# Mixer B lead-in: the rotary turns of the first nine pieces are shared out anew between GpSimd and VectorE, and the turned values are handled earlier

A Trainium2 kernel in raw Bass, reviewed for correctness before it was run.

## The reference

~~~python
import math
import jax, jax.numpy as jnp
from jax import lax
import numpy as np
D_MODEL = 1024
BATCH = 1
SEQ = 1024
DEPTH = 2
DEC_BATCH = 8
DEC_SEQ = 1
PAST_LEN = 4096
PAGE_SIZE = 128
HEAD_DIM = 64
ROT_DIM = HEAD_DIM // 4
ROPE_THETA = 500000.0
DILATED_GROUPS = ((128, 1), (512, 4), (2048, 16))
N_GROUPS_A = len(DILATED_GROUPS)
N_HEADS_A = D_MODEL // HEAD_DIM
N_HEADS_B = D_MODEL // HEAD_DIM
N_KV_HEADS_B = 2
GQA_B = N_HEADS_B // N_KV_HEADS_B
WINDOW_B = 128
BLOCK_B = 128
D_FF = 2816
CONV_W = 3
N_MIXERS = 2
N_LAYERS_A = (DEPTH + 1) // 2
N_LAYERS_B = DEPTH // 2
ALPHA = (2.0 * DEPTH) ** 0.25
BETA = (8.0 * DEPTH) ** -0.25
LN_EPS = 1e-5
NEG_INF = -1e30
SCALE = 1.0 / math.sqrt(HEAD_DIM)
kernel_name = "hybrid_dilated_swa_sink_convffn_step"
def rope(x, pos):
    half = ROT_DIM // 2
    inv_freq = ROPE_THETA ** (-jnp.arange(half, dtype=jnp.float32) * 2.0 / ROT_DIM)
    ang = pos.astype(jnp.float32)[:, None] * inv_freq[None, :]
    ang = ang.reshape((ang.shape[0],) + (1,) * (x.ndim - 3) + (half,))
    cos, sin = jnp.cos(ang), jnp.sin(ang)
    x1, x2, rest = x[..., :half], x[..., half:ROT_DIM], x[..., ROT_DIM:]
    return jnp.concatenate([(x1 * cos - x2 * sin).astype(x.dtype),
                            (x2 * cos + x1 * sin).astype(x.dtype), rest], axis=-1)
def layer_norm(x, g, b):
    xf = x.astype(jnp.float32)
    mu = xf.mean(-1, keepdims=True)
    var = jnp.square(xf - mu).mean(-1, keepdims=True)
    return ((xf - mu) * lax.rsqrt(var + LN_EPS) * g + b).astype(x.dtype)
def band_pair(xb):
    prev = jnp.concatenate([jnp.zeros_like(xb[:, :1]), xb[:, :-1]], axis=1)
    return jnp.concatenate([prev, xb], axis=2)
def masked_softmax_lse(s, mask):
    s = jnp.where(mask, s, NEG_INF)
    m = s.max(axis=-1, keepdims=True)
    e = jnp.exp(s - m)
    den = e.sum(axis=-1, keepdims=True)
    return e / den, (m + jnp.log(den))[..., 0]
def sink_softmax(s, mask, sinks):
    sink = sinks.astype(jnp.float32).reshape((1, N_KV_HEADS_B, GQA_B) + (1,) * (s.ndim - 3))
    s = jnp.where(mask, s, NEG_INF)
    m = jnp.maximum(s.max(axis=-1, keepdims=True), sink)
    e = jnp.exp(s - m)
    return e / (e.sum(axis=-1, keepdims=True) + jnp.exp(sink - m))
def merge_by_denominator(outs, lses):
    o = jnp.stack(outs)
    w = jax.nn.softmax(jnp.stack(lses), axis=0)
    return jnp.sum(w[..., None] * o, axis=0)
def a_project(x, pos, w_qkv):
    B, T, _ = x.shape
    qkv = (x @ w_qkv).reshape(B, T, N_GROUPS_A, 3, N_HEADS_A, HEAD_DIM)
    return rope(qkv[:, :, :, 0], pos), rope(qkv[:, :, :, 1], pos), qkv[:, :, :, 2]
def dilated_band_attention(q, k, v, win, dil):
    B, S, H, Dh = q.shape
    band = win // dil
    L = S // dil
    nb = -(-L // band)
    Lp = nb * band
    def to_classes(t):
        t = t.reshape(B, L, dil, H, Dh).transpose(0, 2, 1, 3, 4).reshape(B * dil, L, H, Dh)
        return jnp.pad(t, ((0, 0), (0, Lp - L), (0, 0), (0, 0))).reshape(B * dil, nb, band, H, Dh)
    qb = to_classes(q)
    kk = band_pair(to_classes(k))
    vv = band_pair(to_classes(v))
    s = jnp.einsum('nbqhd,nbphd->nhbqp', qb, kk).astype(jnp.float32) * SCALE
    i = jnp.arange(band)[:, None]
    p = jnp.arange(2 * band)[None, :]
    dist = band + i - p
    blk = jnp.arange(nb)[:, None, None]
    mask = (dist >= 0) & (dist <= band) & ((blk > 0) | (p >= band))
    probs, lse = masked_softmax_lse(s, mask)
    o = jnp.einsum('nhbqp,nbphd->nbqhd', probs, vv)
    o = o.reshape(B, dil, Lp, H, Dh)[:, :, :L].transpose(0, 2, 1, 3, 4).reshape(B, S, H, Dh)
    lse = lse.transpose(0, 2, 3, 1).reshape(B, dil, Lp, H)[:, :, :L].transpose(0, 2, 1, 3).reshape(B, S, H)
    return o, lse
def mixer_a_prompt(x, pos, w_qkv, w_o):
    B, S, _ = x.shape
    q, k, v = a_project(x, pos, w_qkv)
    outs, lses, states = [], [], []
    for g, (win, dil) in enumerate(DILATED_GROUPS):
        o, lse = dilated_band_attention(q[:, :, g], k[:, :, g], v[:, :, g], win, dil)
        outs.append(o)
        lses.append(lse)
        keep = min(win, S)
        states.append(jnp.stack([k[:, S - keep:, g], v[:, S - keep:, g]], axis=1))
    y = merge_by_denominator(outs, lses).astype(x.dtype).reshape(B, S, N_HEADS_A * HEAD_DIM) @ w_o
    return y, states
def mixer_a_sample(x, pos, bufs, w_qkv, w_o):
    B, T, _ = x.shape
    q, k, v = a_project(x, pos, w_qkv)
    outs, lses, states = [], [], []
    for g, (win, dil) in enumerate(DILATED_GROUPS):
        buf = bufs[g]
        L = buf.shape[2]
        new_st = jnp.concatenate([buf[:, :, T:], jnp.stack([k[:, :, g], v[:, :, g]], axis=1)], axis=2)
        idx = L + jnp.arange(T)[:, None] - dil * jnp.arange(win // dil + 1)[None, :]
        valid = idx >= 0
        in_head = (idx < T)[None, None, :, :, None, None]
        g_head = buf[:, :, jnp.clip(idx, 0, T - 1)]
        g_tail = new_st[:, :, jnp.clip(idx - T, 0, L - 1)]
        kvg = jnp.where(in_head, g_head, g_tail)
        s = jnp.einsum('bthd,btkhd->bhtk', q[:, :, g], kvg[:, 0]).astype(jnp.float32) * SCALE
        probs, lse = masked_softmax_lse(s, valid[None, None])
        outs.append(jnp.einsum('bhtk,btkhd->bthd', probs, kvg[:, 1]))
        lses.append(lse.transpose(0, 2, 1))
        states.append(new_st)
    y = merge_by_denominator(outs, lses).astype(x.dtype).reshape(B, T, N_HEADS_A * HEAD_DIM) @ w_o
    return y, states
def b_project(x, pos, w_qkv, b_qkv):
    B, T, _ = x.shape
    qkv = x @ w_qkv + b_qkv
    nq = N_HEADS_B * HEAD_DIM
    nkv = N_KV_HEADS_B * HEAD_DIM
    q = rope(qkv[..., :nq].reshape(B, T, N_KV_HEADS_B, GQA_B, HEAD_DIM), pos)
    k = rope(qkv[..., nq:nq + nkv].reshape(B, T, N_KV_HEADS_B, HEAD_DIM), pos)
    v = qkv[..., nq + nkv:].reshape(B, T, N_KV_HEADS_B, HEAD_DIM)
    return q, k, v
def mixer_b_prompt(x, pos, w_qkv, b_qkv, sinks, w_o, b_o):
    B, S, _ = x.shape
    q, k, v = b_project(x, pos, w_qkv, b_qkv)
    nb = S // BLOCK_B
    qb = q.reshape(B, nb, BLOCK_B, N_KV_HEADS_B, GQA_B, HEAD_DIM)
    kk = band_pair(k.reshape(B, nb, BLOCK_B, N_KV_HEADS_B, HEAD_DIM))
    vv = band_pair(v.reshape(B, nb, BLOCK_B, N_KV_HEADS_B, HEAD_DIM))
    s = jnp.einsum('bnqhgd,bnphd->bhgnqp', qb, kk).astype(jnp.float32) * SCALE
    i = jnp.arange(BLOCK_B)[:, None]
    p = jnp.arange(2 * BLOCK_B)[None, :]
    dist = BLOCK_B + i - p
    blk = jnp.arange(nb)[:, None, None]
    mask = (dist >= 0) & (dist < WINDOW_B) & ((blk > 0) | (p >= BLOCK_B))
    probs = sink_softmax(s, mask, sinks)
    o = jnp.einsum('bhgnqp,bnphd->bnqhgd', probs, vv).astype(x.dtype).reshape(B, S, N_HEADS_B * HEAD_DIM)
    keep = min(WINDOW_B, S)
    return o @ w_o + b_o, jnp.stack([k[:, S - keep:], v[:, S - keep:]], axis=1)
def mixer_b_sample(x, pos, buf, w_qkv, b_qkv, sinks, w_o, b_o):
    B, T, _ = x.shape
    q, k, v = b_project(x, pos, w_qkv, b_qkv)
    L = buf.shape[2]
    kf = jnp.concatenate([buf[:, 0], k], axis=1)
    vf = jnp.concatenate([buf[:, 1], v], axis=1)
    s = jnp.einsum('bthgd,brhd->bhgtr', q, kf).astype(jnp.float32) * SCALE
    dist = L + jnp.arange(T)[:, None] - jnp.arange(L + T)[None, :]
    mask = (dist >= 0) & (dist < WINDOW_B)
    probs = sink_softmax(s, mask, sinks)
    o = jnp.einsum('bhgtr,brhd->bthgd', probs, vf).astype(x.dtype).reshape(B, T, N_HEADS_B * HEAD_DIM)
    return o @ w_o + b_o, jnp.stack([kf[:, T:], vf[:, T:]], axis=1)
def conv_ffn(x, prev, w_up, conv_w, conv_b, w_down):
    T = x.shape[1]
    gu = x @ w_up
    g, u = gu[..., :D_FF], gu[..., D_FF:]
    gfull = jnp.concatenate([prev.astype(g.dtype), g], axis=1)
    gc = conv_b + sum(conv_w[j] * gfull[:, j:j + T] for j in range(CONV_W))
    return (jax.nn.silu(gc) * u) @ w_down, gfull[:, T:]
def setup_inputs(seed: int = 0) -> dict:
    key = jax.random.key(seed)
    ks = jax.random.split(key, 24)
    f32 = jnp.float32
    def nrm(k, shape, scale):
        return jax.random.normal(k, shape, f32) * scale
    x_prompt = nrm(ks[0], (BATCH, SEQ, D_MODEL), 1.0)
    x_sample = nrm(ks[1], (DEC_BATCH, DEC_SEQ, D_MODEL), 1.0)
    cache_a1 = nrm(ks[2], (N_LAYERS_A, DEC_BATCH, 2, min(DILATED_GROUPS[0][0], PAST_LEN), N_HEADS_A, HEAD_DIM), 1.0)
    cache_a2 = nrm(ks[3], (N_LAYERS_A, DEC_BATCH, 2, min(DILATED_GROUPS[1][0], PAST_LEN), N_HEADS_A, HEAD_DIM), 1.0)
    cache_a3 = nrm(ks[4], (N_LAYERS_A, DEC_BATCH, 2, min(DILATED_GROUPS[2][0], PAST_LEN), N_HEADS_A, HEAD_DIM), 1.0)
    cache_b = nrm(ks[5], (N_LAYERS_B, DEC_BATCH, 2, min(WINDOW_B, PAST_LEN), N_KV_HEADS_B, HEAD_DIM), 1.0)
    state_ffn = nrm(ks[6], (DEPTH, DEC_BATCH, CONV_W - 1, D_FF), 1.0)
    wa = nrm(ks[7], (N_LAYERS_A, D_MODEL, N_GROUPS_A, 3, N_HEADS_A * HEAD_DIM), D_MODEL ** -0.5)
    w_qkv_a = (wa * jnp.array([1.0, 1.0, BETA], f32)[:, None]).reshape(N_LAYERS_A, D_MODEL, -1)
    w_o_a = nrm(ks[8], (N_LAYERS_A, N_HEADS_A * HEAD_DIM, D_MODEL), (N_HEADS_A * HEAD_DIM) ** -0.5 * BETA)
    col_scale_b = jnp.concatenate([jnp.ones(((N_HEADS_B + N_KV_HEADS_B) * HEAD_DIM,), f32),
                                   jnp.full((N_KV_HEADS_B * HEAD_DIM,), BETA, f32)])
    w_qkv_b = nrm(ks[9], (N_LAYERS_B, D_MODEL, (N_HEADS_B + 2 * N_KV_HEADS_B) * HEAD_DIM), D_MODEL ** -0.5) * col_scale_b
    b_qkv_b = nrm(ks[10], (N_LAYERS_B, (N_HEADS_B + 2 * N_KV_HEADS_B) * HEAD_DIM), 0.02)
    sinks_b = nrm(ks[11], (N_LAYERS_B, N_HEADS_B), 0.5)
    w_o_b = nrm(ks[12], (N_LAYERS_B, N_HEADS_B * HEAD_DIM, D_MODEL), (N_HEADS_B * HEAD_DIM) ** -0.5 * BETA)
    b_o_b = nrm(ks[13], (N_LAYERS_B, D_MODEL), 0.02)
    w_up = nrm(ks[14], (DEPTH, D_MODEL, 2 * D_FF), D_MODEL ** -0.5)
    conv_w = nrm(ks[15], (DEPTH, CONV_W, D_FF), 0.5)
    conv_b = nrm(ks[16], (DEPTH, D_FF), 0.02)
    w_down = nrm(ks[17], (DEPTH, D_FF, D_MODEL), D_FF ** -0.5 * BETA)
    ln_g = 1.0 + nrm(ks[18], (DEPTH, 2, D_MODEL), 0.02)
    ln_b = nrm(ks[19], (DEPTH, 2, D_MODEL), 0.02)
    return {"x_prompt": x_prompt, "x_sample": x_sample,
            "cache_a1": cache_a1, "cache_a2": cache_a2, "cache_a3": cache_a3,
            "cache_b": cache_b, "state_ffn": state_ffn,
            "w_qkv_a": w_qkv_a, "w_o_a": w_o_a,
            "w_qkv_b": w_qkv_b, "b_qkv_b": b_qkv_b, "sinks_b": sinks_b, "w_o_b": w_o_b, "b_o_b": b_o_b,
            "w_up": w_up, "conv_w": conv_w, "conv_b": conv_b, "w_down": w_down,
            "ln_g": ln_g, "ln_b": ln_b}
def reference(x_prompt, x_sample, cache_a1, cache_a2, cache_a3, cache_b, state_ffn,
              w_qkv_a, w_o_a, w_qkv_b, b_qkv_b, sinks_b, w_o_b, b_o_b,
              w_up, conv_w, conv_b, w_down, ln_g, ln_b):
    caches_a = (cache_a1, cache_a2, cache_a3)
    pos_p = jnp.arange(x_prompt.shape[1], dtype=jnp.int32)
    pos_s = PAST_LEN + jnp.arange(x_sample.shape[1], dtype=jnp.int32)
    xp, xs = x_prompt, x_sample
    new_a_p = [[] for _ in range(N_GROUPS_A)]
    new_a_s = [[] for _ in range(N_GROUPS_A)]
    new_b_p, new_b_s, new_f_p, new_f_s = [], [], [], []
    for i in range(DEPTH):
        j = i // N_MIXERS
        if i % N_MIXERS == 0:
            hp, st_p = mixer_a_prompt(xp, pos_p, w_qkv_a[j], w_o_a[j])
            hs, st_s = mixer_a_sample(xs, pos_s, [c[j] for c in caches_a], w_qkv_a[j], w_o_a[j])
            for g in range(N_GROUPS_A):
                new_a_p[g].append(st_p[g])
                new_a_s[g].append(st_s[g])
        else:
            hp, st_p = mixer_b_prompt(xp, pos_p, w_qkv_b[j], b_qkv_b[j], sinks_b[j], w_o_b[j], b_o_b[j])
            hs, st_s = mixer_b_sample(xs, pos_s, cache_b[j], w_qkv_b[j], b_qkv_b[j], sinks_b[j], w_o_b[j], b_o_b[j])
            new_b_p.append(st_p)
            new_b_s.append(st_s)
        xp = layer_norm(ALPHA * xp + hp, ln_g[i, 0], ln_b[i, 0])
        xs = layer_norm(ALPHA * xs + hs, ln_g[i, 0], ln_b[i, 0])
        zeros_prev = jnp.zeros((xp.shape[0], CONV_W - 1, D_FF), xp.dtype)
        fp, sp = conv_ffn(xp, zeros_prev, w_up[i], conv_w[i], conv_b[i], w_down[i])
        fs, ss = conv_ffn(xs, state_ffn[i], w_up[i], conv_w[i], conv_b[i], w_down[i])
        new_f_p.append(sp)
        new_f_s.append(ss)
        xp = layer_norm(ALPHA * xp + fp, ln_g[i, 1], ln_b[i, 1])
        xs = layer_norm(ALPHA * xs + fs, ln_g[i, 1], ln_b[i, 1])
    return (xp, xs,
            jnp.stack(new_a_p[0]), jnp.stack(new_a_s[0]),
            jnp.stack(new_a_p[1]), jnp.stack(new_a_s[1]),
            jnp.stack(new_a_p[2]), jnp.stack(new_a_s[2]),
            jnp.stack(new_b_p), jnp.stack(new_b_s),
            jnp.stack(new_f_p), jnp.stack(new_f_s))
_drawn_inputs = setup_inputs
def setup_inputs(seed=0):
    import zlib
    import numpy as np
    out = dict(_drawn_inputs(seed))
    spreads = {}
    factors = {'sinks_b': 25.268, 'b_o_b': 3.823, 'conv_b': 8.0}
    for name, (base, spread) in spreads.items():
        noise = np.random.default_rng([zlib.crc32(name.encode()), seed]).standard_normal(out[name].shape)
        drawn = base * np.exp(spread * noise) if base else spread * noise
        out[name] = __import__('jax').numpy.asarray(drawn.astype(out[name].dtype))
    for name, factor in factors.items():
        out[name] = (out[name] * factor).astype(out[name].dtype)
    return out
~~~

## The kernel before

This version passed the check below.

Parts that the change does not touch are left out, as marked.

~~~python
import math
from contextlib import ExitStack
import numpy as np
import concourse.bass as bass
from concourse import mybir
F32 = mybir.dt.float32
F32R = mybir.dt.float32r
ALU = mybir.AluOpType
ACT = mybir.ActivationFunctionType
AX_X = mybir.AxisListType.X
P = 128
D = 1024
SEQ = 1024
NS = 8
T = SEQ + NS
PAST = 4096
HD = 64
NH = D // HD
ROT = HD // 4
THETA = 500000.0
GROUPS = ((128, 1), (512, 4), (2048, 16))
NG = len(GROUPS)
DIL = [d for _, d in GROUPS]
NKV_B = 2
GQA_B = NH // NKV_B
DFF = 2816
ALPHA = (2.0 * 2) ** 0.25
LN_EPS = 1e-5
SCALE = 1.0 / math.sqrt(HD)
BIG = 1e30
KT = D // P
PAIRS = NH // 2
QT = SEQ // P
FT = DFF // P
CHUNKS = ((0, 352), (352, 352), (704, T - 704))
NCH = len(CHUNKS)
CW = 352
KEYS = 128
# ... lines 39 to 48 left out
def semaphore(nc, name, sems):
    sems.append(nc.alloc_semaphore(name))
# ... lines 51 to 83 left out
SUPER = QT // 2
CHUNKS_AT = ((0, 1, 2), (3, 4), (5, 6), (7, 8))
SPLIT_AT = {0: 1, 1: 2, 3: 3}
TURNED_AT = ((0,), (1, 2), (3, 4), (5,))
# ... lines 88 to 95 left out
def mixer_a(nc, x_hi, x_lo, dram, s_roll):
    ctx = ExitStack()
    sems = []
    with ctx:
        def sb(name, shape, dt=F32):
            return ctx.enter_context(nc.sbuf_tensor("a_" + name, shape, dt))
        def ps(name):
            return ctx.enter_context(nc.psum_tensor("a_" + name, [P, 512], F32))
        def sem(name):
            return semaphore(nc, "a_" + name, sems)
# ... lines 106 to 134 left out
        with ExitStack() as lent:
            def sb_lent(name, shape):
                return lent.enter_context(nc.sbuf_tensor("a_" + name, shape, F32R))
# ... lines 138 to 163 left out
        RD = len(ring)
# ... lines 165 to 184 left out
        NI = PAIRS * NG
        NB = NI * 3
        NU = NI * SUPER
# ... lines 188 to 310 left out
        def _(act):
            def split_w(b):
                act.wait_ge(w_in[b % 2], 16 * (b // 2 + 1))
                need(act, s_gemm, 3 * (b - 1))
                act.copy(w_hi[:, b % 2], raw[:, b % 2]).then_inc(s_whi, 1)
            split_w(0)
            for i in range(KT):
                act.wait_ge(x_in[i], 16)
                act.copy(x_hi[:, i, :], o[:, (i % 6) // NG, i % NG, :]).then_inc(s_xhi, 1)
            def copy_stats(q):
                need(act, s_sttr, q)
                need(act, s_stout, 16 * (q - 1))
                act.copy(stT[:, :], x_bank[0:96, 0:P]).then_inc(s_stcp, 1)
            def weigh(q):
                need(act, s_dd, q)
# ... lines 326 to 348 left out
            def high_probs(u):
                need(act, s_pv, 2 * u)
                for j in range(2):
                    c0 = 2 * first_key(u, j)
                    need(act, s_ptr, 2 * u + j + 1)
                    act.copy(pt_hi[:, j, c0:], pt_bank[j][:, c0:]).then_inc(s_pthi, 1)
            def high_v(u, i, s):
                need(act, s_vtr, 2 * i + s + 1)
                need(act, s_pv, 2 * (u - 1))
                act.copy(v_hi[:, 4 * s:4 * s + 4, :].rearrange("p a b -> p (a b)"), x_bank[:, :]).then_inc(s_vhi, 1)
            def high_turned(i1, r):
                g1 = i1 % NG
# ... lines 361 to 366 left out
                act.copy(class_tiles(kq_hi[i1 % 2][:, r // 3, :], g1)[:, :, a:b],
                         class_major(qp[:, r % 2, 0:n], g1)).then_inc(s_kqhi, 1)
            def evacuate(i1, c):
                g1 = i1 % NG
# ... lines 371 to 379 left out
                if c < 3:
                    act.copy(ev[:, c % 2, 0:width], bank[:, 0:width]).then_inc(s_evac, 1)
                elif c < 6:
                    act.mul(ev[:, c % 2, 0:width], bank[:, 0:width], -SCALE).then_inc(s_evac, 1)
                else:
                    n = min(width, SEQ - off)
                    if n < width:
                        act.copy(vt[:, SEQ:T], bank[:, n:width])
                    a, b = off // DIL[g1], (off + n) // DIL[g1]
                    act.copy(class_tiles(vt[:, 0:SEQ], g1)[:, :, a:b], class_major(bank[:, 0:n], g1)).then_inc(s_evac, 1)
            def body(u, i, s):
                q, g = pair_group(i)
# ... lines 392 to 422 left out
            for half in range(2):
                for g in range(NG):
                    act.wait_ge(s_dtr, half * NG + g + 1)
                    act.copy(pts[:, half, g, :], (pv_bank, gb[0])[(half * NG + g) % 2][:, 0:P]).then_inc(s_dpts, 1)
            weigh(PAIRS)
            store_merged(act, PAIRS - 1)
        @block.gpsimd
        def _(pool):
# ... lines 431 to 433 left out
            def turn(i1, r):
# ... lines 435 to 440 left out
                pool.tensor_tensor(qp[:, r % 2, 0:width], ev[:, r % 2, 0:width], cos[:, off:off + width],
                                   ALU.mult).then_inc(s_t2, 1)
                need(pool, s_t1, k + 1)
                need(pool, s_t2, k + 1)
                pool.tensor_tensor(qp[:, r % 2, 0:width], rot[:, 0:width], qp[:, r % 2, 0:width],
                                   ALU.add).then_inc(s_qp, 1)
                need(pool, s_kqhi, k + 1)
                need(pool, s_qp, k + 1)
                a, b = off // DIL[g1], (off + n) // DIL[g1]
                hi = class_tiles(kq_hi[i1 % 2][:, r // 3, :], g1)[:, :, a:b]
                lo = class_tiles(kq_lo[i1 % 2][:, r // 3, :], g1)[:, :, a:b]
                pool.tensor_tensor(lo, class_major(qp[:, r % 2, 0:n], g1), f32(hi), ALU.subtract).then_inc(s_kqlo, 1)
            pool.memset(vt[HD:P, 0:QT * P], 0.0).then_inc(s_zero, 1)
            pool.wait_ge(s_zero, 1)
# ... lines 455 to 465 left out
            pool.memset(qbd[2], 0.0).then_inc(s_qz, 1)
            pool.wait_ge(s_t2, 6 * NI)
            pool.memset(qbd[0], 0.0).then_inc(s_qz, 1)
            pool.wait_ge(s_t1, 6 * NI)
            pool.memset(qbd[1], 0.0).then_inc(s_qz, 1)
            pool.wait_ge(s_kqhi, 6 * NI)
# ... lines 472 to 477 left out
            last.then_inc(s_qbd, 1)
            pool.wait_ge(s_qp, 6 * NI)
            for dst, name in ((sel_h, "sel_h"), (sel_b, "sel_b"), (own, "own")):
                pool.dma_start(dst, dram[name]).then_inc(s_dcon, 16)
# ... lines 482 to 486 left out
        def _(dve):
# ... lines 488 to 560 left out
            def low_v(i, s):
                need(dve, s_vhi, 2 * i + s + 1)
                dve.tensor_tensor(v_lo[:, 4 * s:4 * s + 4, :].rearrange("p a b -> p (a b)"), x_bank[:, :],
                                  f32(v_hi[:, 4 * s:4 * s + 4, :].rearrange("p a b -> p (a b)")),
                                  ALU.subtract).then_inc(s_vlo, 1)
            def turn(i1, r):
                k = 6 * i1 + r
                off, width = CHUNKS[r % 3]
                need(dve, s_evac, 9 * i1 + r + 1)
                need(dve, s_qp, k)
                dve.stream_shuffle(rot[:, 0:width], ev[:, r % 2, 0:width], mask=swap).then_inc(s_shuf, 1)
                need(dve, s_shuf, k + 1)
                dve.tensor_tensor(rot[:, 0:width], rot[:, 0:width], sin[:, off:off + width], ALU.mult).then_inc(s_t1, 1)
            def body(u, i, s):
                q, g = pair_group(i)
# ... lines 576 to 598 left out
            def clear_keys():
                dve.wait_ge(s_evac, 9 * NI)
                for half in range(2):
                    dve.memset(key_bank[half][:, 0:NG * kc], 0.0).then_inc(s_gz, 1)
# ... lines 603 to 656 left out
        def _(pe):
# ... lines 658 to 709 left out
            def transpose_v(i, s):
# ... lines 711 to 719 left out
                for k in range(4):
                    last = pe.transpose(x_bank[:, k * P:(k + 1) * P], vt[:, (4 * s + k) * P:(4 * s + k + 1) * P], ident[:, :])
                last.then_inc(s_vtr, 1)
            def chunk(i1, c):
                off, width = CHUNKS[c % 3]
# ... lines 725 to 829 left out
UP_BLOCKS = 2 * FT
DOWN_PIECES = (8, 8, 6)
FFN_BLOCKS = UP_BLOCKS + KT * len(DOWN_PIECES)
N_BLOCKS = NCH * (KT + FFN_BLOCKS)
N_STAGES = 2 * NCH
RING = 3
AHEAD = (0, 3, 2)
MEAN_AT, VAR_AT = (0, 0, 4), (1, 0, 4)
RES_LAG = (0, 0, 2, 0, 0, 0)
ROWS_AT = NCH * KT + UP_BLOCKS + 4
# ... lines 840 to 851 left out
NORM = [("mean", 0, 0), ("center", 0, 0), ("square", 0, 0)]
NORM += [x for k in (1, 2, 3) for x in (("center", k, k), ("square", k, k), ("add", k, k + 1))]
NORM += [("fold", 0, 5), ("var", 0, 6), ("dev", 0, 6), ("inverse", 0, 6)]
NORM += [x for k in range(4) for x in (("scale", k, 7 + k), ("high", k, 7 + k), ("affine", k, 8 + k), ("low", k, 9 + k))]
NORM.sort(key=lambda x: x[2])
LAST = [("mean", 0)] + [(x, k) for x in ("center", "square") for k in range(4)] + [("add", k) for k in (1, 2, 3)]
LAST += [("fold", 0), ("var", 0), ("dev", 0), ("inverse", 0)] + [(x, k) for x in ("scale", "high", "affine", "low") for k in range(4)]
def norm_block(stage, what, at):
    end = stage_end(stage)
# ... lines 861 to 872 left out
def mixer_b_constants(zb):
    views, at = {}, 0
    flat = zb[:, :, :].rearrange("p m c -> p (m c)")
    for name, size in (("cos", T), ("sin", T), ("mask", 2 * P), ("ident", P), ("nsink", NH), ("bias", 3 + PAIRS)):
        views[name] = flat[:, at:at + size]
        at += size
    return views
def trunk(nc, x_hi, x_lo, banks, ring, zb, dram, layer):
# ... lines 881 to 885 left out
    with ctx:
        def sb(name, shape, dt=F32):
            return ctx.enter_context(nc.sbuf_tensor(f"t{layer}_" + name, shape, dt))
        def sem(name):
            return semaphore(nc, f"t{layer}_" + name, sems)
# ... lines 891 to 962 left out
        def _(sp):
# ... lines 964 to 1003 left out
            if not final:
                views = mixer_b_constants(zb)
                sp.wait_ge(s_blk, N_BLOCKS)
                for part, name in (("cos", "cos"), ("sin", "sin"), ("mask", "mask_b"), ("ident", "ident"), ("bias", "bias_b")):
                    sp.dma_start(views[part], dram[name]).then_inc(s_next, 16)
                sp.dma_start(views["nsink"], dram["sinks"].partition_broadcast(P)).then_inc(s_next, 16)
# ... lines 1010 to 1022 left out
        def _(act):
            def split(b):
                cols = slice(0, pieces(b) * P)
                act.wait_ge(w_in[b % RING], 16 * (b // RING + 1))
                need(act, s_blk, b - RING + 1)
                act.copy(w_hi[:, b % RING, cols], raw[:, b % RING, cols]).then_inc(s_whi, 1)
            def split_o(c, q):
                src, hi, _ = o_part(c, q)
                act.wait_ge(o_in[q], 16 * (c + 1))
                act.copy(hi, src).then_inc(s_ohi, 1)
            def add_bias(b, c, m):
                n = CHUNKS[c][1]
# ... lines 1035 to 1041 left out
            def high_h(c, m):
                n = CHUNKS[c][1]
                act.wait_ge(s_mul, unit(c, m) + 1)
                act.copy(h_hi[:, m, 0:n], acc[:, unit(c, m) % 3, 0:n]).then_inc(s_hhi, 1)
            def gate_rows(b, c, m):
                n = CHUNKS[c][1]
                act.wait_ge(s_blk, b)
                need(act, s_conv, unit(c, m) - 1)
                need(act, s_save, unit(c, m) - 1)
                act.copy(gbuf[:, m % 2, 2:2 + n], g_bank[m % 2][:, 0:n]).then_inc(s_gev, 1)
            def squares(stage, k):
                n, zz = CHUNKS[stage % NCH][1], z[stage % 2]
# ... lines 1054 to 1197 left out
        def _(dve):
# ... lines 1199 to 1283 left out
            def norm(stage, what, k):
# ... lines 1285 to 1292 left out
                if what == "scale":
                    scale(stage, k)
                if what == "low" and not stored(stage):
                    low_x(stage, k)
            def sample_rows():
# ... lines 1298 to 1416 left out
def mixer_b(nc, x_hi, x_lo, banks, ring, zb, dram):
    ctx = ExitStack()
    sems = []
    with ctx:
        def sb(name, shape, dt=F32):
            return ctx.enter_context(nc.sbuf_tensor("b_" + name, shape, dt))
        def sem(name):
            return semaphore(nc, "b_" + name, sems)
        raw, w_hi, w_lo = ring
        views = mixer_b_constants(zb)
        cos, sin, mask, ident, nsink, bias = (views[name] for name in ("cos", "sin", "mask", "ident", "nsink", "bias"))
        k_hi = sb("k_hi", [P, NKV_B, SEQ], F32R)
        k_lo = sb("k_lo", [P, NKV_B, SEQ], F32R)
# ... lines 1430 to 1433 left out
        vt = sb("vt", [P, T])
        vraw = sb("vraw", [P, 4, NKV_B, HD])
        ev = sb("ev", [P, 2, CW])
        rot = sb("rot", [P, CW])
        t2 = sb("t2", [P, CW])
        qp = sb("qp", [P, 2, CW])
        sp = sb("sp", [P, 3, 2, 2, 2 * P])
        pt_hi, pt_lo = ([sb(name, [P, 2, 4 * P], F32R), w[:, 2, :].rearrange("p (i k) -> p i k", i=2)]
# ... lines 1442 to 1466 left out
        kd = raw[:, 0:2, :].rearrange("p v (b k) -> p v b k", b=NS)
        flat = vraw[:, :, :, :].rearrange("p a b c -> p (a b c)")
        om, pts = (flat[:, 256 * k:256 * k + 256].rearrange("p (h c) -> p h c", h=2) for k in range(2))
        kc = KEYS + 1
        gb = banks[6:8]
        gemm_bank = gb[0]
        s_bank, pt_bank, v_bank = banks[0:2], banks[2:4], banks[4:6]
        pv_bank = v_bank[0]
        s_prep, s_vt = sem("prep"), sem("vt")
        w_in = [sem("w_in0"), sem("w_in1")]
        s_whi, s_wlo, s_gemm, s_evac = (sem(x) for x in ("whi", "wlo", "gemm", "evac"))
        s_shuf, s_t1, s_t2, s_qp, s_rhi, s_rlo = (sem(x) for x in ("shuf", "t1", "t2", "qp", "rhi", "rlo"))
        r_out = [sem("r_out0"), sem("r_out1")]
        s_vout, s_vtr, s_vev, s_vhi, s_vlo = (sem(x) for x in ("vout", "vtr", "vev", "vhi", "vlo"))
        (s_scores, s_masked, s_min, s_shift, s_probs, s_es, s_den, s_rden, s_normed, s_ptr, s_pthi, s_ptlo, s_pv,
         s_oev) = (sem(x) for x in ("scores", "masked", "min", "shift", "probs", "es", "den", "rden",
                                            "normed", "ptr", "pthi", "ptlo", "pv", "oev"))
        o_out = [sem("o_out0"), sem("o_out1")]
        (s_dcon, s_dk, s_dvs, s_dz, s_dkey, s_dmin, s_dexp, s_des, s_dstep, s_dnorm, s_dtr, s_dpts, s_dn, s_dval, s_dom,
         s_dfin, s_dot) = (sem("d_" + x) for x in ("con", "k", "vs", "z", "key", "min", "exp", "es", "step", "norm", "tr", "pts",
                                                   "dn", "val", "om", "fin", "ot"))
        NBLK = 3 + PAIRS
        PER = QT // 2
        NSTEP = PAIRS * PER
        K0, Q0, V, K1 = range(4)
        WEIGHTS = AHEAD + (1,) + tuple(range(4, NBLK))
        FIRST = ((V, 2), (K0, 2), (Q0, 2), (K1, 0), (K1, 1), (K1, 2))
        LEAD = len(FIRST)
        TURNS = [(K0, 0), (Q0, 0), (K0, 1), (Q0, 1), (K0, 2), (Q0, 2)] + [(b, ch) for b in range(K1, NBLK) for ch in range(3)]
        HELD = (0, 2, 1, 3)
        READY = (2, 4, 6, 6)
        PART = 3 * 3 * KT // PER
        def slot(b):
            return b if b < 3 else (b - 3) % 2
        def is_key(r):
            return TURNS[r][0] in (K0, K1)
        def pair_of(r):
            b = TURNS[r][0]
            return 0 if b == Q0 else b - 3
        def tokens(r):
            off, width = CHUNKS[TURNS[r][1]]
            return off, width, min(width, SEQ - off)
        def place(r, keys, queries):
            off, width, n = tokens(r)
            return keys[:, int(TURNS[r][0] == K1), off:off + n] if is_key(r) else queries[:, pair_of(r) % 2, off:off + n]
        def stores_before(r):
            return len([x for x in range(r % 2, r, 2) if is_key(x)])
        def first_key(s, i):
            return P if s % PER == 0 and i == 0 else 0
        def projected(s):
            n, j = divmod(s, PER)
            return LEAD + 3 * n + j - 1 if 0 <= s and j > 0 and n + 1 < PAIRS else None
        def rotated(s):
            c = projected(s - 1)
            return None if c is None else c + 3
        def lowered(s):
            c = projected(s - 2)
            return None if c is None else c + 3
        def steps(body):
            for s in range(NSTEP + 3):
                body(s)
        ctx.callback(clear, nc, sems)
        block = ctx.enter_context(nc.Block())
        @block.sync
        def _(sp_e):
# ... lines 1532 to 1534 left out
            def store(r):
                off, width, n = tokens(r)
                need(sp_e, s_qp, r + 1)
                rows = slice(HD, 2 * HD) if TURNS[r][0] == K1 else slice(0, HD)
                sp_e.dma_start(dram["kT_b"][rows, off:off + width], qp[0:HD, r % 2, 0:width]).then_inc(r_out[r % 2], 16)
            def store_o(n):
                need(sp_e, s_oev, PER * (n + 1))
# ... lines 1542 to 1576 left out
            for i in range(2):
                sp_e.wait_ge(o_out[i], 16 * PAIRS // 2)
                sp_e.wait_ge(r_out[i], 16 * len([r for r in range(i, len(TURNS), 2) if is_key(r)]))
            sp_e.wait_ge(s_dot, 17)
        @block.scalar
        def _(act):
            def split(b):
                act.wait_ge(w_in[slot(b)], 16 * ((b - 3) // 2 + 1))
                act.wait_ge(s_gemm, b - 1 if b < 5 else 3 * (b - 3))
                act.copy(w_hi[:, slot(b)], raw[:, slot(b)]).then_inc(s_whi, 1)
            def evacuate_v(ch):
                off, width = CHUNKS[ch]
                if ch == 2:
                    act.wait_ge(s_gemm, 1)
                src = (v_bank + gb)[ch]
                act.activation(vt[:, off:off + width], src[:, 0:width], ACT.Identity, bias=bias[:, 2:3]).then_inc(s_vt, 1)
            def evacuate(r):
                off, width, n = tokens(r)
                b = WEIGHTS[TURNS[r][0]]
                src = banks[HELD[r]] if r < 4 else gb[(r - 3) % 2]
                if r > 3:
                    need(act, s_gemm, r - 2)
                need(act, s_qp, r - 1)
                act.activation(ev[:, r % 2, 0:width], src[:, 0:width], ACT.Identity, bias=bias[:, b:b + 1],
                               scale=1.0 if is_key(r) else -SCALE).then_inc(s_evac, 1)
            def high(r):
                off, width, n = tokens(r)
                need(act, s_qp, r + 1)
                if n < width and is_key(r):
                    act.copy(kown[:, int(TURNS[r][0] == K1), :], qp[:, r % 2, n:width])
                elif n < width:
                    m = pair_of(r)
                    act.wait_ge(s_dz, 2)
                    for h in range(2):
                        rows = slice(HD * h, HD * h + HD)
                        act.copy(qbd[rows, :, 2 * m // GQA_B, 2 * m + h], qp[rows, r % 2, n:width])
                act.copy(place(r, k_hi, q_hi), qp[:, r % 2, 0:n]).then_inc(s_rhi, 1)
            def high_probs(s):
                for i in range(2):
                    c0 = 2 * first_key(s, i)
                    need(act, s_ptr, 2 * s + i + 1)
                    need(act, s_pv, 2 * s - 2)
                    act.copy(pt_hi[s % 2][:, i, c0:], pt_bank[i][:, c0:]).then_inc(s_pthi, 1)
            def evacuate_o(s):
                n, j = divmod(s, PER)
                need(act, s_pv, 2 * s + 2)
                if j == 0:
                    need(act, o_out[n % 2], 16 * (n // 2))
                for h in range(2):
                    rows = slice(64 * h, 64 * h + 64)
                    last = act.copy(o[rows, n % 2, 2 * j * P:2 * (j + 1) * P].rearrange("p (i q) -> p i q", i=2),
                                    pv_bank[rows, :].rearrange("p (i x q) -> p i x q", i=2, x=2)[:, :, h, :])
                last.then_inc(s_oev, 1)
            def exponentials(s):
                need(act, s_min, s + 1)
                for i in range(2):
                    w0 = first_key(s, i)
                    for h in range(2):
                        act.activation(sp[:, s % 3, i, h, w0:], sp[:, s % 3, i, h, w0:], ACT.Exp,
                                       bias=nm[:, s % 3, i, h:h + 1], scale=-1.0,
                                       accum_out=den[:, s % 3, i, h:h + 1]).then_inc(s_probs, 1)
                need(act, s_shift, s + 1)
                act.activation(es[:, s % 3], ts[:, s % 3], ACT.Exp).then_inc(s_es, 1)
            act.wait_ge(s_prep, 1)
            evacuate(0)
            evacuate(1)
            evacuate_v(0)
            evacuate_v(1)
            for r in range(7):
                high(r)
                evacuate(r + 2)
                if r == 0:
                    evacuate_v(2)
                if r == 1:
                    split(3)
                if r == 2:
                    split(4)
            for u in range(2):
                act.wait_ge(s_vtr, u + 1)
                need(act, s_vlo, 2 * u)
                act.copy(vraw[:, :, :, :].rearrange("p a b c -> p (a b c)"), v_bank[u][:, :]).then_inc(s_vev, 1)
            for r in (7, 8):
                high(r)
            def body(s):
                n, j = divmod(s, PER)
                if 0 <= s - 2 < NSTEP:
                    high_probs(s - 2)
                if 0 <= s - 3:
                    evacuate_o(s - 3)
                if lowered(s) is not None:
                    high(lowered(s))
                if s < NSTEP:
                    exponentials(s)
                    if j == 1 and n + 5 < NBLK:
                        split(n + 5)
                if projected(s) is not None:
                    evacuate(projected(s) + 3)
                if s == NSTEP - 2:
                    act.wait_ge(s_dmin, 1)
                    for half in range(2):
                        act.activation(probs[:, half, 1:], gemm_bank[:, half * kc + 1:(half + 1) * kc], ACT.Exp, scale=-1.0,
                                       bias=nmx[:, half:half + 1], accum_out=dden[:, half:half + 1]).then_inc(s_dexp, 1)
                    act.activation(des, dts, ACT.Exp).then_inc(s_des, 1)
                if s == NSTEP:
                    act.wait_ge(s_dtr, 1)
                    act.copy(pts, gemm_bank[:, 0:2 * P].rearrange("p (h c) -> p h c", h=2)).then_inc(s_dpts, 1)
            steps(body)
        @block.gpsimd
        def _(pool):
            def split(b):
                need(pool, s_whi, b - 2)
                need(pool, s_wlo, b - 3)
                pool.tensor_tensor(w_lo[:, slot(b)], raw[:, slot(b)], f32(w_hi[:, slot(b)]), ALU.subtract).then_inc(s_wlo, 1)
            def rotate(r):
                off, width, n = tokens(r)
                need(pool, s_evac, r + 1)
                pool.tensor_tensor(t2[:, 0:width], ev[:, r % 2, 0:width], cos[:, off:off + width],
                                   ALU.mult).then_inc(s_t2, 1)
                need(pool, s_t1, r + 1)
                need(pool, s_t2, r + 1)
                need(pool, s_rhi, r - 1)
                need(pool, r_out[r % 2], 16 * stores_before(r))
                pool.tensor_tensor(qp[:, r % 2, 0:width], rot[:, 0:width], t2[:, 0:width], ALU.add).then_inc(s_qp, 1)
            def low(r):
                off, width, n = tokens(r)
                need(pool, s_rhi, r + 1)
                need(pool, s_qp, r + 1)
                pool.tensor_tensor(place(r, k_lo, q_lo), qp[:, r % 2, 0:n], f32(place(r, k_hi, q_hi)),
                                   ALU.subtract).then_inc(s_rlo, 1)
            pool.memset(probs[:, :, :], 0.0).then_inc(s_dz, 1)
            pool.memset(qbd[:, :, :, :], 0.0).then_inc(s_dz, 1)
            for r in range(7):
                rotate(r)
                low(r)
            for u in range(2):
                need(pool, s_vev, u + 1)
                for kv in range(NKV_B):
                    src = vraw[:, :, kv, :].unsqueeze(2).broadcast_to((P, 4, 2, HD))
                    hi, lo = v_hi[:, kv, 4 * u:4 * u + 4], v_lo[:, kv, 4 * u:4 * u + 4]
                    pool.tensor_copy(hi, src).then_inc(s_vhi, 1)
                    need(pool, s_vhi, 2 * u + kv + 1)
                    pool.tensor_tensor(lo, src, f32(hi), ALU.subtract).then_inc(s_vlo, 1)
            for r in (7, 8):
                rotate(r)
                low(r)
            def body(s):
                if lowered(s) is not None:
                    low(lowered(s))
                if rotated(s) is not None:
                    rotate(rotated(s))
                n, j = divmod(s, PER)
                if s < NSTEP and j == 1 and n + 5 < NBLK:
                    split(n + 5)
            steps(body)
        @block.vector
        def _(dve):
            swap = [i ^ (ROT // 2) if i < ROT else i for i in range(32)]
            def split(b):
                need(dve, s_whi, b - 2)
                dve.tensor_tensor(w_lo[:, slot(b)], raw[:, slot(b)], f32(w_hi[:, slot(b)]), ALU.subtract).then_inc(s_wlo, 1)
            def rotate(r):
                off, width, n = tokens(r)
                need(dve, s_evac, r + 1)
                need(dve, s_qp, r)
                dve.stream_shuffle(rot[:, 0:width], ev[:, r % 2, 0:width], mask=swap).then_inc(s_shuf, 1)
                need(dve, s_shuf, r + 1)
                dve.tensor_tensor(rot[:, 0:width], rot[:, 0:width], sin[:, off:off + width], ALU.mult).then_inc(s_t1, 1)
            def mask_scores(s):
                n, j = divmod(s, PER)
                need(dve, s_ptr, 2 * (s - 2))
                for i in range(2):
                    w0 = first_key(s, i)
                    for h in range(2):
                        need(dve, s_scores, 4 * s + 3 + h)
                        dve.tensor_tensor_reduce(out=sp[:, s % 3, i, h, w0:],
                                                 in0=s_bank[h][:, 2 * P * i + w0:2 * P * (i + 1)],
                                                 in1=mask[:, w0:], scale=1.0, scalar=3.0e38, op0=ALU.add, op1=ALU.min,
                                                 accum_out=nm0[:, s % 3, i, h:h + 1]).then_inc(s_masked, 1)
                need(dve, s_masked, 4 * s + 4)
                sink = nsink[:, 2 * n:2 * n + 2].unsqueeze(1).broadcast_to((P, 2, 2))
                dve.tensor_tensor(nm[:, s % 3], nm0[:, s % 3], sink, ALU.min).then_inc(s_min, 1)
                need(dve, s_min, s + 1)
                dve.tensor_tensor(ts[:, s % 3], nm[:, s % 3], sink, ALU.subtract).then_inc(s_shift, 1)
            def invert(s):
                need(dve, s_probs, 4 * s + 4)
                need(dve, s_es, s + 1)
                dve.tensor_tensor(den[:, s % 3], den[:, s % 3], es[:, s % 3], ALU.add).then_inc(s_den, 1)
                need(dve, s_den, s + 1)
                dve.reciprocal(rden[:, s % 3], den[:, s % 3]).then_inc(s_rden, 1)
                need(dve, s_rden, s + 1)
                for i in range(2):
                    w0 = first_key(s, i)
                    for h in range(2):
                        dve.tensor_scalar(sp[:, s % 3, i, h, w0:], sp[:, s % 3, i, h, w0:],
                                          rden[:, s % 3, i, h:h + 1], None, ALU.mult).then_inc(s_normed, 1)
            def low_probs(s):
                for i in range(2):
                    c0 = 2 * first_key(s, i)
                    need(dve, s_pthi, 2 * s + i + 1)
                    dve.tensor_tensor(pt_lo[s % 2][:, i, c0:], pt_bank[i][:, c0:], f32(pt_hi[s % 2][:, i, c0:]),
                                      ALU.subtract).then_inc(s_ptlo, 1)
            dve.tensor_scalar(nsink[:, :], nsink[:, :], -1.0, None, ALU.mult)
            dve.tensor_scalar(bias[:, 3:], bias[:, 3:], -SCALE, None, ALU.mult).then_inc(s_prep, 1)
            for r in range(9):
                rotate(r)
                if r == 2:
                    split(3)
                if r == 3:
                    split(4)
            nd = [0]
            def ordered(ins):
                nd[0] += 1
                ins.then_inc(s_dstep, 1)
                dve.wait_ge(s_dstep, nd[0])
            def smallest():
                dve.wait_ge(s_dcon, 16 * 6)
                dve.wait_ge(s_dkey, 1)
                scores = gemm_bank[:, 0:2 * kc].rearrange("p (h c) -> p h c", h=2)[:, :, 1:]
                dve.tensor_scalar(dts, sink[:, 0:1].broadcast_to((P, 2)), -1.0, None, ALU.mult)
                ordered(dve.tensor_reduce(nmx, scores, op=ALU.min, axis=AX_X))
                ordered(dve.tensor_tensor(nmx, nmx, dts, ALU.min))
                dve.tensor_tensor(dts, nmx, sink[:, 0:1].broadcast_to((P, 2)), ALU.add).then_inc(s_dmin, 1)
            def normalise():
                dve.wait_ge(s_dexp, 2)
                dve.wait_ge(s_des, 1)
                ordered(dve.tensor_tensor(dden, dden, des, ALU.add))
                ordered(dve.reciprocal(dden, dden))
                dve.wait_ge(s_dz, 2)
                for half in range(2):
                    last = dve.tensor_scalar(probs[:, half, :], probs[:, half, :], dden[:, half:half + 1], None, ALU.mult)
                last.then_inc(s_dnorm, 1)
                dve.wait_ge(s_dnorm, 1)
                for half in range(2):
                    last = dve.tensor_scalar(dn[:, half], own[:, :, :], probs[:, half, KEYS:kc], None, ALU.mult)
                last.then_inc(s_dn, 1)
            def own_heads():
# ... lines 1813 to 1833 left out
            def body(s):
# ... lines 1835 to 1841 left out
                if rotated(s) is not None:
                    rotate(rotated(s))
                if s == NSTEP - 2:
                    smallest()
# ... lines 1846 to 1852 left out
        def _(pe):
            def chunk(c):
# ... lines 1855 to 1860 left out
                if c > 2:
                    need(pe, s_evac, c + 2)
                for kt in range(KT):
                    cols = slice(kt * P, (kt + 1) * P)
# ... lines 1865 to 1867 left out
            def part(n, j):
                for k in range(PART * j, PART * (j + 1)):
# ... lines 1870 to 1873 left out
                    if r == 0:
                        need(pe, s_evac, c + 2)
                    cols = slice(kt * P, (kt + 1) * P)
                    last = pe.matmul(gb[c % 2][:, 0:width], (w_lo if which == 2 else w_hi)[:, slot(b), cols],
# ... lines 1878 to 1881 left out
            def scores(s):
                n, j = divmod(s, PER)
                kv = 2 * n // GQA_B
                need(pe, s_rlo, READY[j] if n == 0 else 6 + 3 * n + (1, 2, 3, 3)[j])
                if s == 0:
                    pe.wait_ge(s_evac, 4)
                need(pe, s_masked, 4 * s)
                for i in range(2):
# ... lines 1890 to 1906 left out
            def weigh_values(s):
# ... lines 1908 to 1910 left out
                if s == 0:
                    need(pe, s_vlo, 4)
                    need(pe, s_vev, 1)
                for i in range(2):
                    need(pe, s_ptlo, 2 * s + i + 1)
# ... lines 1916 to 1924 left out
            def key_products():
                pe.wait_ge(s_rhi, 3 * (2 + PAIRS))
                pe.wait_ge(s_evac, len(TURNS))
                pe.wait_ge(s_dk, 16 * 4)
                for half in range(2):
# ... lines 1930 to 1965 left out
            for u in range(2):
                for i in range(4):
                    j = 4 * u + i
                    last = pe.transpose(v_bank[u][:, i * P:(i + 1) * P], vt[:, j * P:(j + 1) * P], ident[:, :])
                last.then_inc(s_vtr, 1)
            for c in (4, 5):
                chunk(c)
# ... lines 1973 to 2006 left out
ROLLS = 4 * (4 * (8 + 3)) + 2
def build(nc, dram):
    x_hi = nc.alloc_sbuf_tensor("x_hi", [P, KT, T], F32R)
    x_lo = nc.alloc_sbuf_tensor("x_lo", [P, KT, T], F32R)
    s_roll = nc.alloc_semaphore("rolled")
    mixer_a(nc, x_hi, x_lo, dram, s_roll)
    banks = [nc.alloc_psum_tensor(f"bank{i}", [P, 512], F32) for i in range(8)]
    ring = [nc.alloc_sbuf_tensor(name, [P, RING, KT * P], dt) for name, dt in (("raw", F32), ("w_hi", F32R), ("w_lo", F32R))]
    zb = nc.alloc_sbuf_tensor("zb", [P, KT, CW], F32)
# ... lines 2016 to 2024 left out
def shape_constants():
# ... lines 2026 to 2028 left out
    ang = (pos[:, None] * inv[None, :]).astype(f)
    c, s = np.cos(ang).astype(f).T, np.sin(ang).astype(f).T
    cos, sin = np.ones((P, T), f), np.zeros((P, T), f)
    half = ROT // 2
    for h in (0, HD):
        cos[h:h + half], cos[h + half:h + ROT] = c, c
        sin[h:h + half], sin[h + half:h + ROT] = -s, s
    i, q = np.arange(P)[:, None], np.arange(P)[None, :]
    big = f(BIG)
    cur = np.where(q <= i, f(0), big)
    out = dict(
        cos=cos, sin=sin, ident=np.eye(P, dtype=f),
        mask_a=np.concatenate([np.where(q >= i, f(0), big), cur], 1).astype(f),
        mask_b=np.concatenate([np.where(q > i, f(0), big), cur], 1).astype(f),
# ... lines 2043 to 2064 left out
def lay_out(x_prompt, x_sample, cache_a1, cache_a2, cache_a3, cache_b, state_ffn, w_qkv_a, w_o_a, w_qkv_b,
# ... lines 2066 to 2082 left out
    ins["sink_rows"] = np.tile(np.pad(sinks_b[0], (0, 32 - NH)), 4)[:, None]
# ... lines 2084 to 2096 left out
OUTPUTS = {
# ... lines 2098 to 2100 left out
SCRATCH = {"st_scr": (96, P), "o_scr": (D, T)}
def kernel(**inputs):
# ... lines 2103 to 2106 left out
    dram = {k: nc.dram_tensor(k, v.shape, F32, kind="ExternalInput").ap() for k, v in ins.items()}
    dram.update({k: nc.dram_tensor(k, s, F32, kind="ExternalOutput").ap() for k, s in OUTPUTS.items()})
    dram.update({k: nc.dram_tensor(k, s, F32, kind="Internal").ap() for k, s in SCRATCH.items()})
# ... lines 2110 to 2128 left out
~~~

## The change

The first nine rotary turns of mixer B should stop serialising on GpSimd. GpSimd now writes the cosine product straight into `qp`, one turn ahead, and VectorE, which already holds the sine product in `rot`, adds it in place and signals `s_qp`. The two evacuations of the transposed values and their high/low splits move in among turns 5 and 6, on ScalarE and GpSimd alike. Later turns keep the old `rotate` on GpSimd with its `t2` buffer.

~~~diff
--- before.py
+++ after.py
@@ -1494,8 +1494,10 @@
         LEAD = len(FIRST)
         TURNS = [(K0, 0), (Q0, 0), (K0, 1), (Q0, 1), (K0, 2), (Q0, 2)] + [(b, ch) for b in range(K1, NBLK) for ch in range(3)]
         HELD = (0, 2, 1, 3)
         READY = (2, 4, 6, 6)
+        EARLY = 9
+        TURNED_AFTER = (5, 6)
         PART = 3 * 3 * KT // PER
         def slot(b):
             return b if b < 3 else (b - 3) % 2
         def is_key(r):
@@ -1650,12 +1652,13 @@
                 if r == 1:
                     split(3)
                 if r == 2:
                     split(4)
-            for u in range(2):
-                act.wait_ge(s_vtr, u + 1)
-                need(act, s_vlo, 2 * u)
-                act.copy(vraw[:, :, :, :].rearrange("p a b c -> p (a b c)"), v_bank[u][:, :]).then_inc(s_vev, 1)
+                if r in TURNED_AFTER:
+                    u = TURNED_AFTER.index(r)
+                    act.wait_ge(s_vtr, u + 1)
+                    need(act, s_vlo, 2 * u)
+                    act.copy(vraw[:, :, :, :].rearrange("p a b c -> p (a b c)"), v_bank[u][:, :]).then_inc(s_vev, 1)
             for r in (7, 8):
                 high(r)
             def body(s):
                 n, j = divmod(s, PER)
@@ -1696,30 +1699,39 @@
                 need(pool, s_t2, r + 1)
                 need(pool, s_rhi, r - 1)
                 need(pool, r_out[r % 2], 16 * stores_before(r))
                 pool.tensor_tensor(qp[:, r % 2, 0:width], rot[:, 0:width], t2[:, 0:width], ALU.add).then_inc(s_qp, 1)
+            def cosine(r):
+                off, width, n = tokens(r)
+                need(pool, s_evac, r + 1)
+                need(pool, s_rhi, r - 1)
+                need(pool, s_rlo, r - 1)
+                need(pool, r_out[r % 2], 16 * stores_before(r))
+                pool.tensor_tensor(qp[:, r % 2, 0:width], ev[:, r % 2, 0:width], cos[:, off:off + width],
+                                   ALU.mult).then_inc(s_t2, 1)
             def low(r):
                 off, width, n = tokens(r)
                 need(pool, s_rhi, r + 1)
                 need(pool, s_qp, r + 1)
                 pool.tensor_tensor(place(r, k_lo, q_lo), qp[:, r % 2, 0:n], f32(place(r, k_hi, q_hi)),
                                    ALU.subtract).then_inc(s_rlo, 1)
             pool.memset(probs[:, :, :], 0.0).then_inc(s_dz, 1)
             pool.memset(qbd[:, :, :, :], 0.0).then_inc(s_dz, 1)
-            for r in range(7):
-                rotate(r)
-                low(r)
-            for u in range(2):
+            def turned_values(u):
                 need(pool, s_vev, u + 1)
                 for kv in range(NKV_B):
                     src = vraw[:, :, kv, :].unsqueeze(2).broadcast_to((P, 4, 2, HD))
                     hi, lo = v_hi[:, kv, 4 * u:4 * u + 4], v_lo[:, kv, 4 * u:4 * u + 4]
                     pool.tensor_copy(hi, src).then_inc(s_vhi, 1)
                     need(pool, s_vhi, 2 * u + kv + 1)
                     pool.tensor_tensor(lo, src, f32(hi), ALU.subtract).then_inc(s_vlo, 1)
-            for r in (7, 8):
-                rotate(r)
+            cosine(0)
+            for r in range(EARLY):
+                if r + 1 < EARLY:
+                    cosine(r + 1)
                 low(r)
+                if r in TURNED_AFTER:
+                    turned_values(TURNED_AFTER.index(r))
             def body(s):
                 if lowered(s) is not None:
                     low(lowered(s))
                 if rotated(s) is not None:
@@ -1776,10 +1788,14 @@
                     dve.tensor_tensor(pt_lo[s % 2][:, i, c0:], pt_bank[i][:, c0:], f32(pt_hi[s % 2][:, i, c0:]),
                                       ALU.subtract).then_inc(s_ptlo, 1)
             dve.tensor_scalar(nsink[:, :], nsink[:, :], -1.0, None, ALU.mult)
             dve.tensor_scalar(bias[:, 3:], bias[:, 3:], -SCALE, None, ALU.mult).then_inc(s_prep, 1)
-            for r in range(9):
+            for r in range(EARLY):
                 rotate(r)
+                need(dve, s_t1, r + 1)
+                need(dve, s_t2, r + 1)
+                width = tokens(r)[1]
+                dve.tensor_tensor(qp[:, r % 2, 0:width], rot[:, 0:width], qp[:, r % 2, 0:width], ALU.add).then_inc(s_qp, 1)
                 if r == 2:
                     split(3)
                 if r == 3:
                     split(4)
~~~

## The check

The check is the build for the chip, then a run in the instruction-level simulator with its race detector on. The run must end, and the outputs must be finite and agree with the reference within bounds. The ways it can end:

A. it passes
B. a data race: two accesses to the same memory (SBUF, PSUM or DRAM) that nothing orders, a PSUM bank conflict among them
C. a semaphore race: a wait that different increments can meet, or an increment or clear that is not ordered with a wait and can change what the wait sees
D. deadlock or hang: instructions wait on each other for ever, whether the build finds the cycle, the simulator stops, or the run times out
E. NaN or inf turns up in an output or on the way
F. wrong values: finite, but they differ from the reference by more than the check allows
G. a read of memory that was never written or still holds another tile's data, or an access out of bounds
H. the build refuses the kernel: no space, an operand or instruction that the hardware rules do not allow, or a check of the builder such as low-precision accumulation
I. the chip stops the program with an error

## The review, before the run

**`qp[:, r % 2]`.** This buffer carries the most risk, because two engines now write it. `cosine(r)` on GpSimd overwrites the slot of turn r-2.
- The readers of turn r-2 are `high` (ScalarE), `low` (GpSimd) and the key store (DMA). `cosine` waits `s_rhi` r-1, `s_rlo` r-1 and `r_out[r % 2]` at `16 * stores_before(r)`, which covers all three.
- For r = 8, `stores_before` counts turns 0, 2, 4 and 6, so the wait is 64. For r = 7 it is 0, since turns 1, 3 and 5 are queries.
- VectorE's in-place add waits `s_t1` r+1 and `s_t2` r+1. It therefore follows the cosine write and, through it, all the old readers.
- `high`, `low` and `store` wait `s_qp` r+1, which now comes from the add. Input and output ranges are identical, so the in-place add is exact.

**`ev`.** `evacuate(r)` waits `s_qp` r-1. That add came after the shuffle of turn r-2 (same engine, `s_shuf`, `s_t1`) and after the cosine read (`s_t2`). Safe.

**`rot`.** `rotate(r)` on VectorE waits `s_qp` r, which is its own previous add. Safe.

**Semaphore counts.** `s_t2` gets nine increments from `cosine`, and `rotate(9)` makes the tenth and waits for 10. `s_qp` gets nine from VectorE and then continues from GpSimd. GpSimd's tenth follows its wait on `s_t1` 10, which VectorE raises only after waiting `s_qp` 9, so the increments of the two engines cannot mix. `projected` starts at 6, so the first body turn is 9 and no turn is skipped or repeated.

**Deadlock, traced through turns 4 to 8.**
- GpSimd issues `cosine(r+1)` after `low(r-1)` and before `low(r)`. It needs `s_rlo` r and `s_rhi` r, both about turns already finished.
- ScalarE at r = 5 runs `high(5)`, then `evacuate(7)`, which needs `s_gemm` 5, then the copy of `v_bank[0]`. Chunk 4 needs `s_evac` 6, given at r = 3. The transposes precede chunk 4 in the PE stream, so `s_vtr` is already up.
- GpSimd's `cosine(6)` comes before `low(5)` and `turned_values(0)`, so VectorE can finish turn 6 meanwhile.
- At r = 6 ScalarE runs `high(6)`, then `evacuate(8)`, where chunk 5 needs `s_evac` 7 from r = 4. It then waits `s_vlo` 2, which `turned_values(0)` gives without waiting on anything later.
- `cosine(7)` needs `s_evac` 8, given before the first `vraw` copy. `cosine(8)` needs `s_evac` 9, given before the second. `high(7)` and `high(8)` follow. No cycle.

**Weight splits.** VectorE's `split(3)` now sits behind the add of turn 2, hence behind `r_out[0]` 16. This could block only if the sync queue put a load that needs that split ahead of `store(0)`. That queue's order is not shown, and this is the place that deserves the least trust. A load of block 5 ahead of the first key store would be a strange order. `split(4)` behind turn 3 adds no store beyond `store(0)`.

**`vraw` and the value banks.** The single `vraw` is rewritten only after `s_vlo` 2, when both key heads of u = 0 have been read. PE's first `weigh_values` still waits `s_vlo` 4 and `s_vev` 1, so `pv_bank` is not written under ScalarE's read. By the Trainium skill's PSUM page, two engines on one bank and quadrant collide; these waits keep them apart.

**Rules and numerics.** The add has two fp32 SBUF inputs, both starting at partition 0, so the different-quadrant hang described in the Trainium skill's VectorE page does not apply. GpSimd touches SBUF only. The arithmetic is still `rot + ev*cos`, with the same order and widths. Each turn writes its full `width` before any read, so no unwritten data is read.

**Scope.** `width` and `u` at function level do not disturb the closures, which bind their own. `t2` is now first written at turn 9, before its first read.

Chances: A 0.90, B 0.03, C 0.01, D 0.04, E 0.002, F 0.01, G 0.003, H 0.004, I 0.001.

Forecast: A

## The result

The version passed the check. It also gave the right result on a Trainium2 chip.

## An earlier try

An earlier version of this change failed with a data race:

~~~text
RaceCondition: Single-core race (core 0)
WRITE(b_qp) without proper synchronization with prior op READ(b_qp) which is Pool instruction #945, but this WRITE is only synchronized with Pool instructions through #943.
Prior Instruction I-29163 :  PL TensorTensor wait:S[b_qp]>=1 out=[dt.float32r@b_k_lo_set:[[2048, 128], [1, 352]]] in=[dt.float32@b_qp_set:[[704, 128], [1, 352]], dt.float32@b_k_hi_set:[[2048, 128], [1, 352]]] op=AluOpType.subtract  update:S[b_rlo]++1
Current Instruction I-29167 :  PL TensorTensor wait:S[b_r_out0]>=16 out=[dt.float32@b_qp_set:[[704, 128], [1, 352]]] in=[dt.float32@b_ev_set:[[704, 128], [1, 352]], dt.float32@zb_set+352:[[2816, 128], [1, 352]]] op=AluOpType.mult  update:S[b_t2]++1
~~~

From that version to this one:

~~~diff
--- before.py
+++ after.py
@@ -1698,18 +1698,19 @@
                 need(pool, s_t1, r + 1)
                 need(pool, s_t2, r + 1)
                 need(pool, s_rhi, r - 1)
                 need(pool, r_out[r % 2], 16 * stores_before(r))
                 pool.tensor_tensor(qp[:, r % 2, 0:width], rot[:, 0:width], t2[:, 0:width], ALU.add).then_inc(s_qp, 1)
             def cosine(r):
                 off, width, n = tokens(r)
                 need(pool, s_evac, r + 1)
                 need(pool, s_rhi, r - 1)
+                need(pool, s_rlo, r - 1)
                 need(pool, r_out[r % 2], 16 * stores_before(r))
                 pool.tensor_tensor(qp[:, r % 2, 0:width], ev[:, r % 2, 0:width], cos[:, off:off + width],
                                    ALU.mult).then_inc(s_t2, 1)
             def low(r):
                 off, width, n = tokens(r)
                 need(pool, s_rhi, r + 1)
                 need(pool, s_qp, r + 1)
                 pool.tensor_tensor(place(r, k_lo, q_lo), qp[:, r % 2, 0:n], f32(place(r, k_hi, q_hi)),
                                    ALU.subtract).then_inc(s_rlo, 1)
~~~

## Which parts matter

Each of these was run through the same check:

- the change without its part at lines 1654 to 1657 (from `for u in range(2):`) of the kernel before: passed the check
- the change without its part at lines 1780 to 1782 (from `for r in range(9):`) of the kernel before: deadlocked ("DeadlockException: Deadlock detected! / simulate(): machine quiescent with 47 timeline(s) still parked — deadlock: /   core 0 I-28363: parked on SemWait { wait: SyncWait { sync_type: semaphore, id: 112, ant_name: Some("b_qp"), wait_mode: sem_ge_imm, wait_value: Some(1), wait_reg: None }, receive_overhead_ns: 0 }")

## Why

**The reuse of `qp`.** `cosine(r)` writes the slot that turn r-2 used. In the printed code its readers after the add are `high(r-2)`, `low(r-2)` and, for key turns, the store. The line `need(pool, s_rlo, r - 1)` covers `low`, `need(pool, s_rhi, r - 1)` covers `high`, and `need(pool, r_out[r % 2], 16 * stores_before(r))` covers the store.

**The earlier try decides the first of these.** It differed only in lacking the `s_rlo` wait, and it raced. The prior read waits `S[b_qp]>=1`, so it is `low(0)`. The write waits `S[b_r_out0]>=16` and reads the cosine table at offset 352. `stores_before` is 0, 1 and 2 for turns 0, 2 and 4, so this write is `cosine(2)`.

In GpSimd's code the order is `cosine(0)`, `cosine(1)`, `low(0)`, `cosine(2)`. The other waits of `cosine(2)` lead back to GpSimd's part of the turns only through turn 0's add: `evacuate(2)`, `high(0)` and `store(0)` each wait `s_qp` 1. That add waits `s_t2` 1, which is `cosine(0)`, and `cosine(0)` comes before `low(0)`. Sitting later in the same engine's stream was not enough for the detector.

The old `rotate` needed no such wait. It wrote `t2` first and then waited `need(pool, s_t2, r + 1)` before touching `qp`. That wait on GpSimd's own later instruction came after `low(r-2)` in the stream. In the old lead-in its wait on `s_t1` r+1 gave the same order by a second path: VectorE's `rotate(r)` waits `s_qp` r, which GpSimd's own add of turn r-1 raised after `low(r-2)`. `cosine` has neither wait, and `s_qp` now comes from VectorE, so both paths are gone. `rotate(9)` still has the first.

**Who raises `s_qp`.** In the lead-in only VectorE's new add raises it; from turn 9 on, GpSimd's `rotate` does. The run that kept VectorE's old loop deadlocked with a wait on `b_qp` at value 1. On GpSimd, `low(0)` waits `s_qp` 1 in the lead loop, and the first remaining increment is in `rotate(9)`, in `body`, after that loop. So `low(0)` waits for an instruction behind it in its own queue. The message does not name the engine of the parked instruction it shows.

At the change of hands, the tenth increment of `s_qp`, which is GpSimd's first, waits `s_t1` 10. VectorE raises that only after `need(dve, s_qp, r)` with r = 9, so the two engines' increments do not mix.

**The in-place add.** `need(dve, s_t2, r + 1)` puts it after the cosine write, and so after all old readers of the slot. `need(dve, s_t1, r + 1)` makes the sine product in `rot` complete. The next shuffle into `rot` waits `s_qp`. Dropping either of the first two waits should expose an unfinished operand; not run.

**The turned values.** `vraw` is single. The second copy waits `need(act, s_vlo, 2 * u)`, that is 2, which `turned_values(0)` gives after reading both key heads. `cosine(6)` precedes `turned_values(0)`, and `cosine(7)` precedes `turned_values(1)`, so turns 6 and 7 can be added on VectorE while GpSimd waits. The run that left ScalarE's two copies after its loop also passed. Their earlier place on ScalarE is therefore not needed for a correct result.

**Not settled.** The `s_rhi` and `r_out` waits of `cosine`, and VectorE's `s_t1` and `s_t2` waits, were not taken out one at a time. No timing is shown, so any gain in speed is open. Whether the earlier try would have given wrong numbers on a chip was not run.

## On a chip

This version also gave the right result on a Trainium2 chip, which answers for that run but not for every relative timing of the engines. The Trainium skill's GPSIMD Engine Reference says that consecutive Pool instructions do not hold the eight cores together, so order between different cores rests on the code's semaphore waits. The two instructions that the detector reported work on the same partitions, and whether the chip needs the wait between them is not shown. The earlier try, without the `s_rlo` wait, has no chip run shown.

## The review in hindsight

The review was right. The deciding step was to list all three readers of the old `qp` slot, GpSimd's own `low` among them, and to match each with a wait: "`cosine` waits `s_rhi` r-1, `s_rlo` r-1 and `r_out[r % 2]` at `16 * stores_before(r)`, which covers all three." The earlier try failed at exactly the pair that `s_rlo` closes.

The handover of `s_qp` from VectorE to GpSimd was also worked out with numbers and agrees with the code. The lead-in trace was sound; the run with ScalarE's copies left late shows further that their placement there is not critical.

One small gap remains. The review rightly named `qp` as the buffer with the most risk and matched the `s_rlo` wait to `low`, but it did not ask why the old `rotate` managed without that wait. The printed code answers this: `rotate` waited for its own `t2` write, and for `s_t1`, before writing `qp`.

## What to carry to other kernels

When a product is moved from a temporary straight into a shared buffer, check whether a wait on the temporary also ordered the write after the engine's own earlier reads. Program order on GpSimd did not satisfy the race detector here; a wait on the reader's own semaphore did. When an increment moves from one engine to another, count every trip on both sides: leaving out the new producer's half left GpSimd waiting for value 1 with the first remaining increment behind that wait in its own queue.
